# A change to a kernel

A Trainium2 kernel in raw Bass. Each change is traced through the code before it is run; then its result is given, and at the end why.

## The inputs

From the reference program:

~~~python
D_MODEL = 1024
BATCH = 1
SEQ = 256
DEPTH = 2
CHUNK = 64
WINDOW = 128
WINDOW_CHUNKS = WINDOW // CHUNK
EPS = 1e-6
NEG_INF = -1e30
N_Q_HEADS = 8
N_KV_HEADS = 2
HEAD_DIM = 64
ATTN_WIDTH = N_Q_HEADS * HEAD_DIM
KV_WIDTH = N_KV_HEADS * HEAD_DIM
GLA_HEADS = 4
GLA_WIDTH = D_MODEL - ATTN_WIDTH
GLA_HEAD_V = GLA_WIDTH // GLA_HEADS
GLA_KEY_WIDTH = GLA_WIDTH // 2
GLA_HEAD_K = GLA_KEY_WIDTH // GLA_HEADS
GATE_RANK = 16
GATE_TAU = 16.0
D_FF = 2816
IN_COLS = ATTN_WIDTH + 2 * KV_WIDTH + 2 * GLA_KEY_WIDTH + GLA_WIDTH + GATE_RANK + GLA_WIDTH
kernel_name = "hymba_swa_sink_gla_macaron"
_drawn_inputs = setup_inputs
def setup_inputs(seed: int = 0) -> dict:
    key = jax.random.key(seed)
    ks = jax.random.split(key, 24)
    nrm = lambda k, shape, scale: jax.random.normal(k, shape, jnp.float32) * scale
    gain = lambda k, shape: 1.0 + 0.02 * jax.random.normal(k, shape, jnp.float32)
    L, D, F = DEPTH, D_MODEL, D_FF
    return {
        "x": jax.random.normal(ks[0], (BATCH, SEQ, D), jnp.float32),
        "ffn1_norm": gain(ks[1], (L, D)),
        "ffn1_w_gate": nrm(ks[2], (L, D, F), D ** -0.5),
        "ffn1_w_up": nrm(ks[3], (L, D, F), D ** -0.5),
        "ffn1_w_down": nrm(ks[4], (L, F, D), F ** -0.5),
        "mix_norm": gain(ks[5], (L, D)),
        "w_in": nrm(ks[6], (L, D, IN_COLS), D ** -0.5),
        "attn_sinks": nrm(ks[7], (L, N_Q_HEADS), 0.5),
        "attn_out_norm": gain(ks[8], (L, ATTN_WIDTH)),
        "gla_gate_up": nrm(ks[9], (L, GATE_RANK, GLA_KEY_WIDTH), GATE_RANK ** -0.5),
        "gla_gate_bias": nrm(ks[10], (L, GLA_KEY_WIDTH), 0.1),
        "gla_out_norm": gain(ks[11], (L, GLA_HEAD_V)),
        "w_out": nrm(ks[12], (L, D, D), D ** -0.5),
        "ffn2_norm": gain(ks[13], (L, D)),
        "ffn2_w_gate": nrm(ks[14], (L, D, F), D ** -0.5),
        "ffn2_w_up": nrm(ks[15], (L, D, F), D ** -0.5),
        "ffn2_w_down": nrm(ks[16], (L, F, D), F ** -0.5),
        "final_norm": gain(ks[17], (D,)),
    }
def setup_inputs(seed=0):
    import zlib
    import numpy as np
    out = dict(_drawn_inputs(seed))
    spreads = {}
    factors = {'ffn1_norm': 3.634,
     'attn_out_norm': 13.384,
     'gla_gate_bias': 2.728,
     'gla_out_norm': 20.429,
     'ffn2_norm': 6.114,
     'final_norm': 8.248,
     'attn_sinks': 4.845}
    for name, (base, spread) in spreads.items():
        noise = np.random.default_rng([zlib.crc32(name.encode()), seed]).standard_normal(out[name].shape)
        drawn = base * np.exp(spread * noise) if base else spread * noise
        out[name] = __import__('jax').numpy.asarray(drawn.astype(out[name].dtype))
    for name, factor in factors.items():
        out[name] = (out[name] * factor).astype(out[name].dtype)
    return out
~~~

## The kernel

This version passes the check below. Parts that the changes do not touch are left out, as marked.

~~~python
from contextlib import ExitStack
import concourse.bass as bass
from concourse import mybir
F32 = mybir.dt.float32
F32R = mybir.dt.float32r
I32 = mybir.dt.int32
ALU = mybir.AluOpType
ACT = mybir.ActivationFunctionType
AX = mybir.AxisListType
P = 128
SEQ = 256
D = 1024
DEPTH = 2
KT = D // P
TT = SEQ // P
FF = 2816
UC = 256
GROUPS = FF // UC
FT = UC // P
CHUNK = 64
NCH = SEQ // CHUNK
HEADS = 8
HD = 64
GH = 4
DK = 64
RANK = 16
TAU = 16.0
EPS = 1e-6
SLOT = KT * UC
WIDE = UC + RANK
# ... lines 31 to 34 left out
G_BIAS = G_ATT + 4
G_GLA = G_BIAS + 2
G_SINK = G_GLA + 1
G_UP = G_SINK + HEADS
NPAR = G_UP + 256
SEEN = 320
K_DIST, K_MASK, K_ID = 0, SEEN, SEEN + P
# ... lines 42 to 53 left out
(M_KV, M_V1, M_Q0, M_Q1, M_QG, M_KG, M_V0, M_R0, M_R1, M_WO) = range(10)
PAIRED = [M_Q0, M_Q1, M_WO, M_WO + 1, M_WO + 2]
BLOCKS = ((1, 64, 192), (0, 256, 128))
ST = 1
# ... lines 58 to 60 left out
RS = 8
# ... lines 62 to 64 left out
def trunk(nc, xt, par_d, gain0_d, cst_d, fg, fu, fd, w_in, w_out, out):
    ctx = ExitStack()
    with ctx:
        def sb(name, shape, dt=F32):
            return ctx.enter_context(nc.sbuf_tensor(name, shape, dt))
        def sem(name):
            return ctx.enter_context(nc.semaphore(name))
        raw = sb("raw", [P, 3, KT * WIDE])
        whi = sb("whi", [P, 3, KT * WIDE], F32R)
# ... lines 74 to 80 stand in the diff
        sq = sb("sq", [P, KT, SEQ])
        sqsum = sb("sqsum", [P, SEQ])
        sqsum_a = sb("sqsum_a", [P, SEQ])
        par = sb("par", [P, NPAR])
        gain0 = sb("gain0", [P, KT])
        cst = sb("cst", [P, NCST])
        ones = sb("ones", [P, P])
        unread = sb("unread", [P, 2])
        keep = sb("keep", [P, SEQ])
        rs_a = sb("rs_a", [P, 8])
        rs_y = sb("rs_y", [P, 8])
        rcol = sb("rcol", [P, TT])
        rB = sb("rB", [P, SEQ])
        work = sb("work", [P, 4 * FT, SEQ])
        a32, s32, u32, h32 = (work[:, FT * i:FT * (i + 1), :] for i in range(4))
# ... lines 96 to 102 left out
        lr_tok = sb("lr_tok", [P, TT, RANK])
        glr = sb("glr", [RANK, SEQ])
        va = sb("va", [P, TT, P])
# ... lines 106 to 112 left out
        qe = sb("qe", [P, 2, SEQ])
# ... lines 114 to 117 left out
        S = sb("S", [P, HEADS, 3 * P])
        PT = sb("PT", [P, HEADS, 3 * P])
        nm = sb("nm", [P, HEADS, 2])
        ds = sb("ds", [P, HEADS, 2])
        es = sb("es", [P, HEADS, 2])
        L = sb("L", [P, HEADS, 2])
        Lt = sb("Lt", [P, HEADS, 2])
        Li = sb("Li", [P, HEADS, 2])
        vg = sb("vg", [P, TT, 4 * P])
        AT = sb("AT", [P, 8, P])
# ... lines 128 to 134 stand in the diff
        ps = [ctx.enter_context(nc.psum_tensor(f"ps{i}", [P, 512], F32)) for i in range(8)]
        acc = [ps[4 + i][:, :].rearrange("p (m t) -> p m t", m=2) for i in range(4)]
        def tiles(bank):
            return ps[bank][:, :].rearrange("p (m t) -> p m t", m=2)
        def split_views(slot, width, halves):
            r, h, lo = raw[:, slot, 0:width], whi[:, slot, 0:width], wlo[:, slot, 0:width]
            if halves:
                r = r.rearrange("p (h n c) -> p h n c", h=2, c=HD)
                h, lo = (w.rearrange("p (n h c) -> p h n c", h=2, c=HD) for w in (h, lo))
            return r, h, lo
        ident = cst[:, K_ID:K_ID + P]
# ... lines 146 to 163 left out
        unit_done = sem("unit_done")
# ... lines 165 to 173 left out
        rs_step = sem("rs_step")
        eps_in = sem("eps_in")
# ... lines 176 to 181 left out
        z_ev, gate_act, lg_done, la_done, b_done, bd_done = (
            sem(n) for n in ("z_ev", "gate_act", "lg_done", "la_done", "b_done", "bd_done"))
        eb_done, enb_done, eend_done = sem("eb_done"), sem("enb_done"), sem("eend_done")
        qg_ev, qe_done, kg_ev, ke_done, kend_done = (
            sem(n) for n in ("qg_ev", "qe_done", "kg_ev", "ke_done", "kend_done"))
        sc_ps, S_ev, max_done, soft_step, nm_done, ds_done = (
            sem(n) for n in ("sc_ps", "S_ev", "max_done", "soft_step", "nm_done", "ds_done"))
        exp_done, es_done, inv_step, pn_done = (
            sem(n) for n in ("exp_done", "es_done", "inv_step", "pn_done"))
# ... lines 191 to 201 stand in the diff
        s_out = sem("stored")
        block = ctx.enter_context(nc.Block())
        def first_piece(q, u, ks, signal):
            w, c = ((fg[0], 0), (fu[0], 0), (fg[0], UC), (fu[0], UC))[u]
            q.dma_start(raw[:, u % 3, ks[0] * UC:(ks[-1] + 1) * UC].rearrange("p (k c) -> p k c", k=len(ks)),
                        w[0, ks[0] * P:(ks[-1] + 1) * P, c:c + UC].rearrange("(k p) c -> p k c", p=P)
                        ).then_inc(signal, 16)
        @block.sync
        def _(sp):
            def load(slot, turn, src, width, shape):
                sp.wait_ge(lo_done, 3 * turn + slot - 2)
                sp.sem_inc(waits_met, 1)
                dst = raw[:, slot, 0:width]
                if shape:
                    dst = dst.rearrange(*shape[0], **shape[1])
                sp.dma_start(dst, src).then_inc(loaded[slot], 16)
            by_k = (("p (k c) -> p k c",), dict(k=KT))
            by_f = (("p (k c) -> p k c",), dict(k=FT))
            def up_unit(w, l, g):
                return w[bass.ds(l, 1), :, bass.ds(g * UC, UC)].rearrange("a (k p) c -> p (a k) c", p=P)
            def down_unit(w, l, g):
                return w[bass.ds(l, 1), bass.ds(g * UC, UC), :].rearrange("a (k p) c -> p (a k) c", p=P)
# ... lines 224 to 244 left out
            for l in range(DEPTH):
# ... lines 246 to 251 left out
                sp.dma_start(par[:, :], par_d[bass.ds(l, 1), :, :].rearrange("a p n -> p (a n)")).then_inc(s_par, 16)
# ... lines 253 to 257 left out
                cols = {M_KV: C_K, M_V1: C_VG + UC, M_QG: C_QG, M_KG: C_KG, M_V0: C_VG,
                        M_R0: C_RG, M_R1: C_RG + UC}
                for i in range(MU):
                    if i in cols:
                        n = WIDTH[i] // KT
                        src, shape = wi[:, :, cols[i]:cols[i] + n], by_k
                    elif i in PAIRED:
                        if i in (M_Q0, M_Q1):
                            c = C_Q + (i - M_Q0) * P
                            dst = raw[:, i % 3, 0:SLOT].rearrange("p (h k c) -> p h k c", h=2, k=KT)
                            halves = [(dst[:, h], wi[:, :, c + h * 4 * HD:c + h * 4 * HD + P]) for h in range(2)]
# ... lines 269 to 278 left out
                    else:
                        ks = WO_K[i - M_WO]
                        shape = (("p (k c) -> p k c",), dict(k=len(ks)))
                        src = w_out[bass.ds(l, 1), ks[0] * P:(ks[-1] + 1) * P, :].rearrange(
# ... lines 283 to 292 left out
            for n in (0, 1, 3):
                a, b = ENDS[n]
                sp.wait_ge(s_fin[n], 1)
                sp.dma_start(out[:, a:b, :], sq[:, a:b, :]).then_inc(s_out, 16)
            sp.wait_ge(s_out, 16 * len(ENDS))
        @block.tensor
        def _(pe):
# ... lines 300 to 314 left out
            def up(slot, turn, bank):
# ... lines 316 to 318 left out
                last.then_inc(unit_done, 1)
            def down(slot, turn, hb, first, alone=False):
# ... lines 321 to 326 left out
                last.then_inc(unit_done, 1)
            def finish(slot, turn, per_k, x_hi, x_lo, alone=False):
                split_ready(slot, turn)
                for m in range(KT):
# ... lines 331 to 333 left out
                    if m == KT - 1:
                        last.then_inc(unit_done, 1)
# ... lines 336 to 343 left out
            def spread(o, call, y, n):
                pe.wait_ge(rs_step, RS * (call + 1))
                for i in range(n):
                    last = pe.transpose(o[i // 4][:, i % 4 * P:(i % 4 + 1) * P], y[:, i:i + 1].to_broadcast([P, P]), ident)
                return last
            def spread_r(call, y):
                spread([ps[3][:, 256:512]], call, y, TT).then_inc(rb_ps, 1)
            def up_pairs(bank, slot, v):
# ... lines 352 to 359 left out
                last.then_inc(unit_done, 1)
# ... lines 361 to 369 left out
            def piece_lo(u, p, bank):
# ... lines 371 to 383 left out
                if p == LAST:
                    last.then_inc(unit_done, 1)
            def first_units():
# ... lines 387 to 410 left out
                last.then_inc(unit_done, 1)
            def begin_ffn(v, t):
# ... lines 413 to 418 left out
                up_tile(tiles(7)[:, 1, :], 1, 1).then_inc(unit_done, 1)
            def ffn(f, l):
# ... lines 421 to 425 left out
                else:
# ... lines 427 to 429 left out
                    up_tile(tiles(0)[:, 1, :], 2, 1).then_inc(unit_done, 1)
# ... lines 431 to 448 left out
            def project(i, t, o, between=None):
                slot, turn = i % 3, t + i // 3
                split_ready(slot, turn)
                for ft in range(FT):
                    last = up_tile(o[:, ft, :], slot, ft)
                    if ft == 0 and between:
                        between()
                last.then_inc(unit_done, 1)
            def project_tokens(i, t, outs, between=None):
                slot, turn = i % 3, t + i // 3
                split_ready(slot, turn)
                per = WIDTH[i] // KT
                for tt in range(TT):
                    for k in range(KT):
                        w_hi, w_lo = weights(slot, k, per, 0, per)
                        x = slice(tt * P, (tt + 1) * P)
                        last = three(outs[tt], xhi[:, k, x], xlo[:, k, x], w_hi, w_lo, k == 0, k == KT - 1)
                    if tt == 0 and between:
                        between()
                last.then_inc(unit_done, 1)
# ... lines 469 to 488 left out
            def mix(l):
# ... lines 490 to 510 left out
                for j in range(2):
                    last = pe.matmul(tiles(4)[:, j, :], par[0:RANK, G_UP + j * P:G_UP + (j + 1) * P], glr[:, :],
                                     start=True, stop=True, skip_group_check=True)
                last.then_inc(logit_ps, 1)
                project(M_Q1, t, tiles(0))
# ... lines 516 to 519 left out
                project(M_QG, t, tiles(1))
# ... lines 521 to 523 left out
                project(M_KG, t, tiles(2))
                for s in range(6, HEADS):
                    scores(s, l)
                project_tokens(M_V0, t, [ps[0][:, 0:UC], ps[0][:, UC:2 * UC]])
# ... lines 528 to 531 left out
                for j in range(2):
                    for tt in range(TT):
                        for h in (2 * j, 2 * j + 1):
                            b, c = DK * (h % 2), (2 * j + tt) * P
                            last = pe.matmul(ps[3 + h % 2][:, c:c + P], ke[b:b + DK, j, tt * P:(tt + 1) * P],
                                             qe[b:b + DK, j, tt * P:(tt + 1) * P],
                                             start=True, stop=True, skip_group_check=True)
                            if j == 1 and tt == TT - 1:
# ... lines 540 to 542 left out
                for j in range(2):
                    for tt in range(TT):
                        last = pe.transpose(ps[1][:, (2 * j + tt) * P:(2 * j + tt + 1) * P],
                                            kend[:, j, tt * P:(tt + 1) * P], ident)
# ... lines 547 to 549 left out
                for j in range(4):
                    bank = (7, 5)[j // 2]
                    pe.wait_ge(pt_ev, HEADS * l + max(2 * j + 2, (6, 7)[j // 2]))
                    for s in (2 * j, 2 * j + 1):
                        b = HD * (s % 2)
                        o = tiles(bank)[b:b + HD, j % 2, :]
                        pe.matmul(o[:, 0:P], va[:, 0, b:b + HD], PT[:, s, 2 * P:3 * P],
                                  start=True, stop=True, skip_group_check=True)
                        pe.matmul(o[:, P:2 * P], va[:, 0, b:b + HD], PT[:, s, 0:P],
                                  start=True, stop=False, skip_group_check=True)
                        last = pe.matmul(o[:, P:2 * P], va[:, 1, b:b + HD], PT[:, s, P:2 * P],
                                         start=False, stop=True, skip_group_check=True)
# ... lines 562 to 567 left out
                for c in range(3):
# ... lines 569 to 571 left out
                    for h in range(GH):
                        j, b, r = h // 2, DK * (h % 2), CHUNK * (c % 2)
                        o = ps[(6, 4, 6)[c]][b:b + DK, (c // 2 * 2 + j) * P:(c // 2 * 2 + j + 1) * P]
                        last = pe.matmul(o, ket[r:r + CHUNK, 2 * j + c // 2, b:b + DK],
                                         vg[r:r + CHUNK, c // 2, h * P:(h + 1) * P],
                                         start=True, stop=True, skip_group_check=True)
                last.then_inc(upd_ps, 1)
                def attention_sums():
                    pe.wait_ge(asum_done, ev)
                    for tt in range(TT):
# ... lines 582 to 620 stand in the diff
                    split_ready(slot, turn)
                    ks = WO_K[i - M_WO]
                    if ks[0] < 4:
                        pe.wait_ge(mlo_done, 4 * l + 1 + ks[0] // 2)
                    else:
                        pe.wait_ge(mlo_done, 4 * l + 3)
                    for n, k in enumerate(ks):
                        for m in range(KT):
                            w_hi, w_lo = weights(slot, n, D, m * P, P)
                            last = three(acc[m // 2][:, m % 2, :], w_hi, w_lo, mixhi[k], mixlo[k],
# ... lines 631 to 638 stand in the diff
            pe.sem_inc(unit_done, ST)
            pe.wait_ge(s_set, 1)
            for _ in range(WARM):
                pe.matmul(ps[3][:, 0:P], ones[:, :], ones[:, :], start=True, stop=True, skip_group_check=True)
            pe.wait_ge(s_set, SETS)
            for l in range(DEPTH):
                ffn(0, l)
                mix(l)
                begin_ffn(3 * l + 2, l * TURNS + FFN_TURN[1])
# ... lines 648 to 650 left out
            def column_sums(squares, first=False, last=False):
                for t in range(TT):
                    done = pe.matmul(ps[3][:, t:t + 1], squares[:, t * P:(t + 1) * P], ones[:, 0:1],
                                     start=first and t == 0, stop=last, skip_group_check=True)
                return done
            def tile_sums(m, **flags):
                pe.wait_ge(sq_done, 2 * (3 * DEPTH - 1) + (3 if m < 6 else m - 2))
                return column_sums(sq[:, m, :], **flags)
# ... lines 659 to 664 left out
            spread_r(5 * DEPTH, rs_y)
            spread([ps[0]], 5 * DEPTH, rs_y, TT).then_inc(rb_ps, 1)
        @block.scalar
        def _(act):
            def split_hi(slot, turn, width=SLOT, halves=False):
                act.wait_ge(loaded[slot], 16 * (turn if slot else turn - 1))
                act.wait_ge(unit_done, ST + 3 * turn + slot - 2)
                r, h, _ = split_views(slot, width, halves)
                nc.scalar.activation(h, r, ACT.Copy).then_inc(hi_done, 1)
            def first_hi(u, p):
                act.wait_ge(s_piece[u][p], 16)
                c = slice(FIRST[p][0] * UC, (FIRST[p][-1] + 1) * UC)
                nc.scalar.activation(whi[:, u, c], raw[:, u, c], ACT.Copy
                                     ).then_inc(hi_piece if p < LAST else hi_done, 1)
            def fourth_hi(p):
                act.wait_ge(s_fourth[p], 16)
                act.wait_ge(unit_done, ST + 1)
                c = slice(2 * p * UC, (2 * p + 2) * UC)
                nc.scalar.activation(whi[:, 0, c], raw[:, 0, c], ACT.Copy
                                     ).then_inc(hi_piece if p < KT // 2 - 1 else hi_done, 1)
            def gains(v, gain):
                for p in range(KT // 2):
                    act.wait_ge(resid_up, 4 * v + p + 1)
                    for m in (2 * p, 2 * p + 1):
                        nc.scalar.activation(xhi[:, m, :], resid[:, m, :], ACT.Copy,
                                             scale=gain[:, m:m + 1]).then_inc(xhi_done, 1)
            def squares():
                for half in range(2):
                    four = slice(4 * half, 4 * half + 4)
                    nc.scalar.activation(sq[:, four, :], resid[:, four, :], ACT.Square).then_inc(sq_done, 1)
            def silu(n):
                act.wait_ge(a_done, n + 1)
                nc.scalar.activation(s32[:, :, :], a32[:, :, :], ACT.Silu).then_inc(silu_done, 1)
            def h_hi(hb, n, turn=None):
                act.wait_ge(h_done, n + 1)
                if turn is not None:
                    act.wait_ge(unit_done, ST + 3 * turn + 2)
                nc.scalar.activation(hhi[hb][:, :, :], h32[:, :, :], ACT.Copy).then_inc(hhi_done, 1)
            def ffn(f, l, after):
# ... lines 704 to 706 left out
                nc.scalar.activation(unread[:, :], ones[:, 0:2], ACT.Silu).then_inc(table_in, 1)
# ... lines 708 to 723 left out
            def mix(l):
# ... lines 725 to 731 left out
                def v_out(i, outs):
                    act.wait_ge(unit_done, ST + 3 * t + i + 1)
                    h = UC * (i == M_V1)
                    for tt in range(TT):
                        nc.scalar.activation(vg[:, tt, h:h + UC], outs[tt], ACT.Copy, scale=rcol[:, tt:tt + 1]
# ... lines 737 to 740 left out
                act.wait_ge(rs_step, RS * (5 * l + 2))
                act.wait_ge(unit_done, ST + 3 * t + M_V1 + 1)
                for tt in range(TT):
                    nc.scalar.activation(lr_tok[:, tt, :], ps[1 + tt][:, UC:WIDE], ACT.Copy,
                                         scale=rcol[:, tt:tt + 1]).then_inc(lr_tok_ev, 1)
                v_out(M_V1, [ps[1][:, 0:UC], ps[2][:, 0:UC]])
                split_mix(4)
                act.wait_ge(vt_ps, ev)
                nc.scalar.copy(va[:, :, :].rearrange("p a b -> p (a b)"), ps[3][:, 0:2 * P]).then_inc(va_ev, 1)
                act.wait_ge(logit_ps, ev)
                for j in range(2):
                    nc.scalar.activation(z[:, j, :], tiles(4)[:, j, :], ACT.Identity,
                                         bias=par[:, G_BIAS + j:G_BIAS + j + 1]).then_inc(z_ev, 1)
# ... lines 754 to 757 left out
                nc.scalar.activation(az[:, :, :], az[:, :, :], ACT.Exp, scale=-1.0).then_inc(gate_act, 1)
# ... lines 759 to 762 left out
                nc.scalar.activation(eb[:, :, :], bb[:, :, :], ACT.Exp, scale=1.0 / TAU).then_inc(eb_done, 1)
                nc.scalar.activation(enb[:, :, :], bb[:, :, :], ACT.Exp, scale=-1.0 / TAU).then_inc(enb_done, 1)
                act.wait_ge(bd_done, ev)
                nc.scalar.activation(bd[:, :, :], bd[:, :, :], ACT.Exp, scale=1.0 / TAU).then_inc(eend_done, 1)
                split_mix(7)
                def exps(half):
                    act.wait_ge(nm_done, 2 * l + half + 1)
                    for s in range(4 * half, 4 * half + 4):
                        for tt, a, n in BLOCKS:
                            e = nc.scalar.activation(S[:, s, a:a + n], S[:, s, a:a + n], ACT.Exp,
                                                     bias=nm[:, s, tt:tt + 1], accum_out=L[:, s, tt:tt + 1])
# ... lines 774 to 777 left out
                def probs_out(s):
                    act.wait_ge(pt_ps, HEADS * l + s + 1)
                    nc.scalar.copy(PT[:, s, :], ps[5 + s % 3][:, 0:3 * P]).then_inc(pt_ev, 1)
# ... lines 781 to 783 left out
                for s in range(HEADS):
                    probs_out(s)
                act.wait_ge(ket_ps, ev)
                nc.scalar.copy(ket[:, :, :].rearrange("p a b -> p (a b)"), ps[1][:, :]).then_inc(ket_ev, 1)
                v_out(M_V0, [ps[0][:, 0:UC], ps[0][:, UC:2 * UC]])
                split_mix(9)
                for b in range(2):
                    act.wait_ge(pv_ps, 2 * l + b + 1)
                    nc.scalar.copy(at32[:, 2 * b:2 * b + 2, :], tiles((7, 5)[b])).then_inc(at_ev, 1)
# ... lines 793 to 820 stand in the diff
            act.wait_ge(s_set, SETS)
            nc.scalar.activation(unread[:, :], ones[:, 0:2], ACT.Copy).then_inc(table_in, 1)
            act.wait_ge(s_gain0, 16)
            for p, ks in enumerate(FIRST):
                act.wait_ge(s_x[p], 16)
                for m in ks:
                    nc.scalar.activation(xhi[:, m, :], resid[:, m, :], ACT.Copy,
                                         scale=gain0[:, m:m + 1]).then_inc(xhi_done, 1)
                for u in range(3):
                    first_hi(u, p)
                some = slice(ks[0], ks[-1] + 1)
                nc.scalar.activation(sq[:, some, :], resid[:, some, :], ACT.Square).then_inc(first_sq, 1)
            for p in range(KT // 2):
                fourth_hi(p)
            for l in range(DEPTH):
                t0 = l * TURNS
                def to_mixer():
# ... lines 838 to 840 left out
                    gains(3 * l + 1, par[:, G_MIX:G_MIX + KT])
# ... lines 842 to 846 left out
                gains(3 * l + 2, par[:, G_FFN2:G_FFN2 + KT])
                split_hi(2, t1)
                squares()
                def to_next():
                    if l < DEPTH - 1:
                        split_hi(0, t0 + TURNS)
                        split_hi(1, t0 + TURNS)
                        gains(3 * l + 3, par[:, G_NEXT:G_NEXT + KT])
# ... lines 855 to 858 left out
            def scaled(m):
                nc.scalar.activation(work[:, m, :], resid[:, m, :], ACT.Copy,
                                     scale=par[:, G_NEXT + m:G_NEXT + m + 1]).then_inc(scaled_done, 1)
            for p in range(KT // 2 - 1):
                act.wait_ge(resid_up, 4 * v + p + 1)
                nc.scalar.activation(sq[:, 2 * p:2 * p + 2, :], resid[:, 2 * p:2 * p + 2, :],
                                     ACT.Square).then_inc(sq_done, 1)
# ... lines 866 to 868 left out
            for m in (KT - 2, KT - 1):
                act.wait_ge(resid_up, 4 * v + m - 2)
                nc.scalar.activation(sq[:, m, :], resid[:, m, :], ACT.Square).then_inc(sq_done, 1)
# ... lines 872 to 874 left out
            nc.scalar.copy(rB[:, :], ps[0][:, 0:256]).then_inc(r_copied, 1)
            for n in (4, 2):
                a, b = ENDS[n]
                act.wait_ge(s_fin[n], 1)
                act.dma_start(out[:, a:b, :], sq[:, a:b, :]).then_inc(s_out, 16)
        @block.vector
        def _(dve):
            def split_lo(slot, turn, width=SLOT, halves=False):
                dve.wait_ge(hi_done, 3 * turn + slot + 1)
                r, h, lo = split_views(slot, width, halves)
                nc.vector.tensor_tensor(lo, r, h.bitcast(F32), ALU.subtract).then_inc(lo_done, 1)
            def gain_lo(v, m, gain):
                dve.wait_ge(xhi_done, KT * v + m + 1)
                nc.vector.scalar_tensor_tensor(out=xlo[:, m, :], in0=resid[:, m, :], scalar=gain[:, m:m + 1],
                                               in1=xhi[:, m, :].bitcast(F32), op0=ALU.mult, op1=ALU.subtract
# ... lines 890 to 906 left out
            def residual(v, last_unit, scale, gain):
                for p in range(KT // 2):
                    if p == 3 and gain is None:
                        for m in range(2):
# ... lines 911 to 913 left out
                            else:
                                dve.wait_ge(unit_done, ST + last_unit + 1)
                            nc.vector.scalar_tensor_tensor(out=x, in0=(acc[p] if m == 0 else tiles(2))[:, 0, :], scalar=scale,
                                                           in1=x, op0=ALU.mult, op1=ALU.add).then_inc(resid_up, 1)
# ... lines 918 to 920 left out
                    else:
                        dve.wait_ge(unit_done, ST + last_unit + 1)
                    x = resid[:, 2 * p:2 * p + 2, :]
                    nc.vector.scalar_tensor_tensor(out=x, in0=acc[p], scalar=scale, in1=x,
                                                   op0=ALU.mult, op1=ALU.add).then_inc(resid_up, 1)
# ... lines 926 to 931 left out
            def rsqrt(call, s, n, count, y):
                base, a = RS * call, rs_a[:, 0:n]
                scale = 0.375 * count ** 0.5
                def then(k, ins):
                    ins.then_inc(rs_step, 1)
                    if k < RS:
                        dve.wait_ge(rs_step, base + k)
# ... lines 939 to 959 left out
            def sum_squares(v, steps):
                dve.wait_ge(sq_done, 2 * v)
                nc.vector.tensor_tensor(flat(0, 4), flat(0, 4), flat(4, 8), ALU.add).then_inc(sum_step, 1)
                dve.wait_ge(sum_step, steps + 1)
                nc.vector.tensor_tensor(flat(0, 2), flat(0, 2), flat(2, 4), ALU.add).then_inc(sum_step, 1)
                dve.wait_ge(sum_step, steps + 2)
                add_eps(sqsum[:, :], sq[:, 0, :], sq[:, 1, :], D).then_inc(sqsum_done, 1)
            def norm_b(v):
                dve.wait_ge(rb_ps, v + 1)
                nc.vector.tensor_copy(rB[:, :], ps[3][:, 256:512]).then_inc(rb_done, 1)
            def r_tiles(n):
                return rB[:, :].unsqueeze(1).to_broadcast([P, n, SEQ])
            def gate_out(n, unit, bank=0):
                dve.wait_ge(unit_done, ST + unit + 1)
                nc.vector.tensor_tensor(a32[:, :, :], tiles(bank), r_tiles(2), ALU.mult).then_inc(a_done, 1)
            def up_out(n, unit, bank=1):
                dve.wait_ge(unit_done, ST + unit + 1)
                nc.vector.tensor_tensor(u32[:, :, :], tiles(bank), r_tiles(2), ALU.mult).then_inc(u_done, 1)
                dve.wait_ge(u_done, n + 1)
                dve.wait_ge(silu_done, n + 1)
                nc.vector.tensor_tensor(h32[:, :, :], s32[:, :, :], u32[:, :, :], ALU.mult).then_inc(h_done, 1)
            def h_lo(hb, n):
                dve.wait_ge(hhi_done, n + 1)
                nc.vector.tensor_tensor(hlo[hb][:, :, :], h32[:, :, :], hhi[hb][:, :, :].bitcast(F32),
                                        ALU.subtract).then_inc(hlo_done, 1)
# ... lines 985 to 1015 left out
            def mix(l):
# ... lines 1017 to 1021 left out
                def done(i):
                    dve.wait_ge(unit_done, ST + 3 * t + i + 1)
# ... lines 1024 to 1030 left out
                nc.vector.tensor_tensor(kv[:, :, :], tiles(0), r_tiles(2), ALU.mult).then_inc(kv_ev, 1)
                split_mix(4)
                dve.wait_ge(lr_ps, ev)
                nc.vector.tensor_copy(glr[:, :], ps[3][0:RANK, 0:SEQ]).then_inc(lr_ev, 1)
# ... lines 1035 to 1052 left out
                nc.vector.scalar_tensor_tensor(out=la[:, :, :], in0=z[:, :, :], scalar=0.0, in1=az[:, :, :],
                                               op0=ALU.min, op1=ALU.subtract).then_inc(la_done, 1)
                dve.wait_ge(la_done, ev)
                for j in range(2):
                    nc.vector.tensor_tensor_scan(bb[:, j, :], keep[:, :], la[:, j, :], 0.0,
                                                 ALU.mult, ALU.add).then_inc(b_done, 1)
# ... lines 1059 to 1065 left out
                sink = par[:, G_SINK:G_SINK + HEADS].unsqueeze(2).to_broadcast([P, HEADS, 2])
                def maxima(half):
                    h = slice(4 * half, 4 * half + 4)
                    n = 2 * l + half
                    dve.wait_ge(S_ev, HEADS * l + 4 * half + 4)
                    for tt, a, w in BLOCKS:
                        nc.vector.tensor_reduce(mx[:, h, tt:tt + 1], S[:, h, a:a + w], AX.X, ALU.max
# ... lines 1073 to 1076 left out
                    nc.vector.tensor_scalar(nm[:, h, :], mx[:, h, :], -1.0, None, ALU.mult).then_inc(nm_done, 1)
                    nc.vector.tensor_tensor(ds[:, h, :], sink[:, h, :], mx[:, h, :], ALU.subtract
                                            ).then_inc(ds_done, 1)
                def normalised(half):
                    h = slice(4 * half, 4 * half + 4)
                    n = 2 * l + half
                    dve.wait_ge(es_done, n + 1)
                    nc.vector.tensor_tensor(Lt[:, h, :], L[:, h, :], es[:, h, :], ALU.add).then_inc(inv_step, 1)
# ... lines 1085 to 1087 left out
                    for s in range(4 * half, 4 * half + 4):
                        for tt, a, w in BLOCKS:
                            e = nc.vector.tensor_scalar(S[:, s, a:a + w], S[:, s, a:a + w], Li[:, s, tt:tt + 1],
                                                        None, ALU.mult)
                        e.then_inc(pn_done, 1)
                done(M_QG)
                nc.vector.scalar_tensor_tensor(out=qe[:, :, :], in0=tiles(1), scalar=DK ** -0.5, in1=r_tiles(2),
                                               op0=ALU.mult, op1=ALU.mult).then_inc(qg_ev, 1)
# ... lines 1096 to 1100 left out
                nc.vector.tensor_tensor(qe[:, :, :], qe[:, :, :], eb[:, :, :], ALU.mult).then_inc(qe_done, 1)
                split_mix(7)
                done(M_KG)
                nc.vector.tensor_tensor(kg[:, :, :], tiles(2), r_tiles(2), ALU.mult).then_inc(kg_ev, 1)
# ... lines 1105 to 1109 left out
                nc.vector.tensor_tensor(ke[:, :, :], kg[:, :, :], enb[:, :, :], ALU.mult).then_inc(ke_done, 1)
                dve.wait_ge(eend_done, ev)
                nc.vector.tensor_tensor(kend[:, :, :], kg[:, :, :], bd[:, :, :], ALU.mult).then_inc(kend_done, 1)
                normalised(0)
                normalised(1)
                for b in range(2):
                    dve.wait_ge(A_ps, 2 * l + b + 1)
                    dve.sem_inc(waits_met, 1)
                    nc.vector.copy_predicated(AT[:, 4 * b:4 * b + 4, :], mask.unsqueeze(1).to_broadcast([P, 4, P]),
                                              ps[3 + b][:, :].rearrange("p (a t) -> p a t", a=4)).then_inc(A_ev, 1)
                split_mix(8)
                dve.wait_ge(upd_ps, ev)
                upd = [ps[(6, 4, 6)[c]][:, c // 2 * 2 * P:(c // 2 + 1) * 2 * P].rearrange("p (j n) -> p j n", j=2)
                       for c in range(3)]
                nc.vector.tensor_copy(Sta[:, 0, :, :], upd[0]).then_inc(st_done, 1)
                for c in (1, 2):
                    dve.wait_ge(st_done, 5 * l + 2 * c - 1)
                    for j in range(2):
                        new = upd[c][:, j, :]
                        last_token = (c + 1) * CHUNK - 1
                        nc.vector.scalar_tensor_tensor(out=Sta[:, c, j, :], in0=Sta[:, c - 1, j, :],
                                                       scalar=eb[:, j, last_token:last_token + 1], in1=new,
                                                       op0=ALU.mult, op1=ALU.add).then_inc(st_done, 1)
                dve.wait_ge(asq_done, 2 * ev)
                nc.vector.tensor_tensor(flat(0, 2), flat(0, 2), flat(2, 4), ALU.add).then_inc(sum_step, 1)
                dve.wait_ge(sum_step, 7 * l + 6)
                add_eps(sqsum_a[:, :], sq[:, 0, :], sq[:, 1, :], 512).then_inc(asum_done, 1)
# ... lines 1137 to 1144 stand in the diff
                        e = nc.vector.scalar_tensor_tensor(out=at32[:, j, :], in0=at32[:, j, :],
                                                           scalar=par[:, G_ATT + j:G_ATT + j + 1],
# ... lines 1147 to 1181 stand in the diff
            nc.vector.memset(AT[:, :, :], 0.0).then_inc(s_set, 1)
            nc.vector.memset(keep[:, :], 1.0).then_inc(s_keep, 1)
            dve.wait_ge(s_keep, 1)
            nc.vector.memset(keep[:, :].rearrange("p (c t) -> p c t", c=NCH)[:, :, 0:1], 0.0).then_inc(s_set, 1)
            nc.vector.memset(S[:, :, 0:64], 0.0).then_inc(s_set, 1)
            dve.wait_ge(s_set, SETS)
            dve.wait_ge(s_gain0, 16)
            for p, ks in enumerate(FIRST):
                dve.wait_ge(s_x[p], 16)
# ... lines 1191 to 1194 left out
                if p >= 2:
# ... lines 1196 to 1198 left out
                    nc.vector.tensor_tensor(flat(0, 2), flat(0, 2), flat(ks[0], ks[-1] + 1), ALU.add
                                            ).then_inc(sum_step, 1)
            dve.wait_ge(sum_step, 3)
            add_eps(sqsum[:, :], sq[:, 0, :], sq[:, 1, :], D).then_inc(sqsum_done, 1)
            dve.sem_inc(resid_up, KT // 2)
            dve.wait_ge(s_cst, 16)
            for l in range(DEPTH):
                t0 = l * TURNS
                t1 = t0 + FFN_TURN[1]
                def to_mixer():
                    split_lo(0, t0 + MIX_TURN, WIDTH[0])
                    dve.wait_ge(s_par, 16 * (l + 1))
                    residual(3 * l + 1, 3 * (t0 + MIX_TURN) - 1, 0.5, par[:, G_MIX:G_MIX + KT])
                    split_lo(1, t0 + MIX_TURN, WIDTH[1])
                def to_next():
                    if l < DEPTH - 1:
                        split_lo(0, t0 + TURNS)
                        residual(3 * l + 3, 3 * (t0 + TURNS) - 1, 0.5, par[:, G_NEXT:G_NEXT + KT])
# ... lines 1217 to 1222 left out
                residual(3 * l + 2, 3 * t1 - 1, 1.0, par[:, G_FFN2:G_FFN2 + KT])
# ... lines 1224 to 1230 left out
            add_eps(sqsum[:, :], sq[:, 2, :], sq[:, 3, :], D).then_inc(sqsum_done, 1)
            dve.wait_ge(ss_done, v + 1)
            rsqrt(5 * DEPTH, ps[3][:, 0:TT], TT, D, rs_y[:, 0:TT])
            dve.wait_ge(rb_ps, v + 1)
            dve.wait_ge(scaled_done, KT)
            for n, (a, b) in enumerate(ENDS[:-1]):
                nc.vector.tensor_tensor(sq[:, a:b, :], work[:, a:b, :],
                                        ps[3][:, 256:512].unsqueeze(1).to_broadcast([P, b - a, SEQ]),
                                        ALU.mult).then_inc(s_fin[n], 1)
        @block.gpsimd
        def _(pool):
            def add(o, a, b):
                return nc.gpsimd.tensor_tensor(o, a, b, ALU.add)
            def flat(a, b):
                return sq[:, a:b, :].rearrange("p m t -> p (m t)")
            pool.wait_ge(sq_done, 2 * (3 * DEPTH - 1) + 2)
            add(flat(2, 4), flat(0, 2), flat(2, 4)).then_inc(sqsum_done, 1)
# ... lines 1248 to 1251 left out
            nc.gpsimd.tensor_tensor(sq[:, a:b, :], work[:, a:b, :],
                                    rB[:, :].unsqueeze(1).to_broadcast([P, b - a, SEQ]), ALU.mult
                                    ).then_inc(s_fin[len(ENDS) - 1], 1)
def _layouts(a):
    import numpy as np
    def tiles(g):
        return np.ascontiguousarray(g.reshape(-1, P).T)
    x = np.ascontiguousarray(a["x"][0].T.reshape(KT, P, SEQ).transpose(1, 0, 2))
    par = np.zeros((DEPTH, P, NPAR), np.float32)
# ... lines 1261 to 1274 left out
    for tt, a, n in BLOCKS:
# ... lines 1276 to 1284 left out
def kernel(**inputs):
# ... lines 1286 to 1289 left out
    x, par, gain0 = _layouts(a)
# ... lines 1291 to 1302 left out
~~~

## The check

Each version is built for the chip and then run in the instruction-level simulator with its race detector on. The run must end, and the outputs must be finite and agree with the reference within bounds. A version can fail by a data race, a semaphore race, a deadlock, NaN or inf, wrong values, a read of memory that it has not written, or a refusal by the build. The simulator fills memory that was never written with NaN and refuses most reads of bytes that still belong to an earlier tile.

## Change 1, to the kernel above

~~~diff
--- before.py
+++ after.py
@@ -74,7 +74,7 @@
         wlo = sb("wlo", [P, 3, KT * WIDE], F32R)
         resid = sb("resid", [P, KT, SEQ])
         rs_v = sb("rs_v", [P, 8])
-        sb("rs_gap", [P, 8])
+        osum = sb("osum", [P, 8])
         sb("gap_x", [P, 96])
         xhi = sb("xhi", [P, KT, SEQ], F32R)
         xlo = sb("xlo", [P, KT, SEQ], F32R)
@@ -128,7 +128,9 @@
         Sta = sb("Sta", [P, 3, 2, P])
         sg = sb("sg", [P, 4, SEQ])
         at32 = work[:, 0:4, :]
-        o32 = work[:, 4:8, :]
+        o_tok = work[:, 4:8, :].rearrange("p (t a) c -> p t (a c)", t=TT)
+        o_sq = sq[:, 4:8, :].rearrange("p (t a) c -> p t (a c)", t=TT)
+        sg_tok = sg[:, :, :].rearrange("p (t a) c -> p t (a c)", t=TT)
         at_parts = h_parts[:, :, :, :].rearrange("p (a b) f t -> p a (b f) t", a=2)
         mixhi = [at_parts[:, 0, k, :] for k in range(4)] + [xhi[:, k, :] for k in range(4, KT)]
         mixlo = [at_parts[:, 1, k, :] for k in range(4)] + [xlo[:, k, :] for k in range(4, KT)]
@@ -191,11 +193,10 @@
         ket_ps, ket_ev, pt_ps, pt_ev, pv_ps, at_ev = (
             sem(n) for n in ("ket_ps", "ket_ev", "pt_ps", "pt_ev", "pv_ps", "at_ev"))
         v_ev, A_ps, A_ev, upd_ps, st_done = (sem(n) for n in ("v_ev", "A_ps", "A_ev", "upd_ps", "st_done"))
-        rg_ev, sg_done, o_ps, o_ev, og_done = (sem(n) for n in ("rg_ev", "sg_done", "o_ps", "o_ev", "og_done"))
+        sg_done, o_ps, og_done, og_ps = (sem(n) for n in ("sg_done", "o_ps", "og_done", "og_ps"))
         asq_done, asum_done, ass_done, rA_ps = (
             sem(n) for n in ("asq_done", "asum_done", "ass_done", "rA_ps"))
-        osq_done, oss_done, rG_ps = (
-            sem(n) for n in ("osq_done", "oss_done", "rG_ps"))
+        osq_done = sem("osq_done")
         am_done, mhi_done, mlo_done = sem("am_done"), sem("mhi_done"), sem("mlo_done")
         scaled_done = sem("scaled_done")
         s_fin = [sem(f"fin{p}") for p in range(len(ENDS))]
@@ -582,39 +583,26 @@
                         last = pe.matmul(ps[3][:, tt:tt + 1], sqsum_a[:, tt * P:(tt + 1) * P], ones[:, 0:1],
                                          start=True, stop=True, skip_group_check=True)
                     last.then_inc(ass_done, 1)
-                project(M_R0, t, tiles(0), attention_sums)
-                def o_tile(h):
-                    return tiles(1 + h % 2)[:, h // 2, :]
+                project_tokens(M_R0, t, [ps[0][:, 0:UC], ps[0][:, UC:2 * UC]], attention_sums)
+                def o_tile(tt, h):
+                    return ps[1 + tt][:, h * P:(h + 1) * P]
                 pe.wait_ge(kg_ev, ev)
-                for h in range(GH):
-                    j = h // 2
-                    for tt in range(TT):
-                        pe.matmul(o_tile(h)[:, tt * P:(tt + 1) * P], vg[:, tt, h * P:(h + 1) * P],
-                                  AT[:, 4 * (h % 2) + 2 * j + tt, :],
-                                  start=(h < 2 and tt == 0), stop=False, skip_group_check=True)
+                for tt in range(TT):
+                    for h in range(GH):
+                        pe.matmul(o_tile(tt, h), AT[:, 4 * (h % 2) + 2 * (h // 2) + tt, :], vg[:, tt, h * P:(h + 1) * P],
+                                  start=h == 0, stop=False, skip_group_check=True)
                 spread([ps[3][:, 256:512]], 5 * l + 2, rs_y, TT).then_inc(rA_ps, 1)
                 pe.wait_ge(st_done, 5 * ev)
-                for j in range(2):
-                    for c in range(1, NCH):
-                        for h in (2 * j, 2 * j + 1):
-                            b = DK * (h % 2)
-                            last = pe.matmul(o_tile(h)[:, c * CHUNK:(c + 1) * CHUNK], Sta[b:b + DK, c - 1, j, :],
-                                             qe[b:b + DK, j, c * CHUNK:(c + 1) * CHUNK],
-                                             start=False, stop=True, skip_group_check=True)
-                            if j == 1 and c == NCH - 1:
-                                last.then_inc(o_ps, 1)
-                def gla_sums():
-                    pe.wait_ge(am_done, 4 * l + 2)
-                    for h in (0, 2, 1, 3):
-                        if h < 2:
-                            pe.wait_ge(osq_done, 2 * l + h + 1)
-                        for tt in range(TT):
-                            last = pe.matmul(ps[3][:, 2 * h + tt:2 * h + tt + 1],
-                                             sq[:, 4 + h, tt * P:(tt + 1) * P], ones[:, 0:1],
-                                             start=True, stop=True, skip_group_check=True)
-                    last.then_inc(oss_done, 1)
-                pe.wait_ge(rg_ev, 2 * l + 1)
-                project(M_R1, t, tiles(0), gla_sums)
+                for cs in ((1,), (2, 3)):
+                    for h in range(GH):
+                        j, b = h // 2, DK * (h % 2)
+                        for c in cs:
+                            r = CHUNK * (c % 2)
+                            last = pe.matmul(o_tile(c // 2, h)[r:r + CHUNK, :], qe[b:b + DK, j, c * CHUNK:(c + 1) * CHUNK],
+                                             Sta[b:b + DK, c - 1, j, :], start=False, stop=True, skip_group_check=True)
+                    last.then_inc(o_ps, 1)
+                pe.wait_ge(sg_done, 4 * l + 2)
+                project_tokens(M_R1, t, [ps[0][:, 0:UC], ps[0][:, UC:2 * UC]])
                 pe.wait_ge(at_ev, 2 * ev)
                 for i in range(M_WO, MU - 1):
                     slot, turn = i % 3, t + i // 3
@@ -631,8 +619,13 @@
                                          k == 0 and m % 2 == 0, False)
                     last.then_inc(unit_done, 1)
                     if i == M_WO + 1:
-                        pe.wait_ge(o_ev, 2 * ev)
-                        spread([ps[1], ps[2]], 5 * l + 3, rs_y, 8).then_inc(rG_ps, 1)
+                        pe.wait_ge(og_done, 2 * ev)
+                        for h in range(GH):
+                            for tt in range(TT):
+                                last = pe.transpose(ps[3 * (h // 2)][:, (h % 2 * TT + tt) * P:(h % 2 * TT + tt + 1) * P],
+                                                    o_tok[:, tt, h * P:(h + 1) * P], ident)
+                            if h % 2:
+                                last.then_inc(og_ps, 1)
                 pe.wait_ge(mlo_done, 4 * ev)
                 i, ks = MU - 1, WO_K[-1]
                 finish(i % 3, t + i // 3, D, [mixhi[k] for k in ks], [mixlo[k] for k in ks])
@@ -793,28 +786,32 @@
                     act.wait_ge(at_ev, 2 * l + b + 1)
                     nc.scalar.activation(sq[:, 2 * b:2 * b + 2, :], at32[:, 2 * b:2 * b + 2, :],
                                          ACT.Square).then_inc(asq_done, 1)
-                def mixed_hi(dst, src):
-                    nc.scalar.activation(dst, src, ACT.Copy).then_inc(mhi_done, 1)
+                def gate_out(i):
+                    act.wait_ge(unit_done, ST + 3 * t + i + 1)
+                    c = UC * (i == M_R1)
+                    for tt in range(TT):
+                        nc.scalar.activation(sg_tok[:, tt, c:c + UC], ps[0][:, tt * UC:(tt + 1) * UC], ACT.Silu,
+                                             scale=rcol[:, tt:tt + 1]).then_inc(sg_done, 1)
                 split_mix(10)
-                act.wait_ge(rg_ev, 2 * l + 1)
-                nc.scalar.activation(sg[:, 0:2, :], sg[:, 0:2, :], ACT.Silu).then_inc(sg_done, 1)
+                gate_out(M_R0)
                 for b in range(2):
-                    act.wait_ge(am_done, 4 * l + b + 1)
-                    mixed_hi(at_parts[:, 0, 2 * b:2 * b + 2, :], at32[:, 2 * b:2 * b + 2, :])
-                for b in range(2):
-                    act.wait_ge(o_ps, 2 * l + b + 1)
-                    nc.scalar.copy(o32[:, b:4:2, :], tiles(1 + b)).then_inc(o_ev, 1)
-                    act.wait_ge(o_ev, 2 * l + b + 1)
-                    nc.scalar.activation(sq[:, 4 + b:8:2, :], o32[:, b:4:2, :],
-                                         ACT.Square).then_inc(osq_done, 1)
+                    act.wait_ge(am_done, 2 * l + b + 1)
+                    nc.scalar.activation(at_parts[:, 0, 2 * b:2 * b + 2, :], at32[:, 2 * b:2 * b + 2, :], ACT.Copy
+                                         ).then_inc(mhi_done, 1)
+                for tt in range(TT):
+                    act.wait_ge(o_ps, 2 * l + tt + 1)
+                    for h in range(GH):
+                        e = nc.scalar.activation(o_sq[:, tt, h * P:(h + 1) * P], ps[1 + tt][:, h * P:(h + 1) * P],
+                                                 ACT.Square, accum_out=osum[:, GH * tt + h:GH * tt + h + 1])
+                    e.then_inc(osq_done, 1)
                 split_mix(11)
-                act.wait_ge(rg_ev, 2 * ev)
-                nc.scalar.activation(sg[:, 2:4, :], sg[:, 2:4, :], ACT.Silu).then_inc(sg_done, 1)
+                gate_out(M_R1)
                 split_mix(12)
                 split_mix(13)
                 for b in range(2):
-                    act.wait_ge(am_done, 4 * l + b + 3)
-                    mixed_hi(xhi[:, 4 + 2 * b:6 + 2 * b, :], o32[:, 2 * b:2 * b + 2, :])
+                    act.wait_ge(og_ps, 2 * l + b + 1)
+                    nc.scalar.activation(xhi[:, 4 + 2 * b:6 + 2 * b, :], tiles(3 * b), ACT.Copy,
+                                         scale=par[:, G_GLA:G_GLA + 1]).then_inc(mhi_done, 1)
                 split_mix(14)
             for p in range(QUEUED):
                 first_piece(act, 0, FIRST[p], s_piece[0][p])
@@ -1137,8 +1134,6 @@
                 split_mix(9)
                 dve.wait_ge(ass_done, ev)
                 rsqrt(5 * l + 2, ps[3][:, 0:TT], TT, 512, rs_y[:, 0:TT])
-                done(M_R0)
-                nc.vector.tensor_tensor(sg[:, 0:2, :], tiles(0), r_tiles(2), ALU.mult).then_inc(rg_ev, 1)
                 dve.wait_ge(rA_ps, ev)
                 for b in range(2):
                     for j in (2 * b, 2 * b + 1):
@@ -1147,35 +1142,34 @@
                                                            in1=ps[3][:, 256:512], op0=ALU.mult, op1=ALU.mult)
                     e.then_inc(am_done, 1)
                 split_mix(10)
-                def mixed_lo(b, dst, src, hi):
-                    dve.wait_ge(mhi_done, 4 * l + b + 1)
-                    nc.vector.tensor_tensor(dst, src, hi.bitcast(F32), ALU.subtract
-                                            ).then_inc(mlo_done, 1)
                 for b in range(2):
                     two = slice(2 * b, 2 * b + 2)
-                    mixed_lo(b, at_parts[:, 1, two, :], at32[:, two, :], at_parts[:, 0, two, :])
-                dve.wait_ge(oss_done, ev)
-                nc.vector.tensor_scalar(rs_v[:, :], ps[3][:, 0:8], EPS * P, None, ALU.add).then_inc(eps_in, 1)
+                    dve.wait_ge(mhi_done, 4 * l + b + 1)
+                    nc.vector.tensor_tensor(at_parts[:, 1, two, :], at32[:, two, :], at_parts[:, 0, two, :].bitcast(F32),
+                                            ALU.subtract).then_inc(mlo_done, 1)
+                dve.wait_ge(osq_done, 2 * ev)
+                nc.vector.tensor_scalar(rs_v[:, :], osum[:, :], EPS * P, None, ALU.add).then_inc(eps_in, 1)
                 dve.wait_ge(eps_in, ev)
                 rsqrt(5 * l + 3, rs_v[:, :], 8, P, rs_y[:, 0:8])
-                done(M_R1)
-                nc.vector.tensor_tensor(sg[:, 2:4, :], tiles(0), r_tiles(2), ALU.mult).then_inc(rg_ev, 1)
                 split_mix(11)
-                dve.wait_ge(sg_done, 2 * ev)
-                nc.vector.scalar_tensor_tensor(out=o32[:, :, :].rearrange("p a b -> p (a b)"),
-                                               in0=o32[:, :, :].rearrange("p a b -> p (a b)"),
-                                               scalar=par[:, G_GLA:G_GLA + 1],
-                                               in1=sg[:, :, :].rearrange("p a b -> p (a b)"),
-                                               op0=ALU.mult, op1=ALU.mult).then_inc(og_done, 1)
+                dve.wait_ge(rs_step, RS * (5 * l + 4))
+                dve.wait_ge(sg_done, 4 * ev)
+                for tt in range(TT):
+                    for h in range(GH):
+                        c = slice(h * P, (h + 1) * P)
+                        e = nc.vector.scalar_tensor_tensor(out=o_tok[:, tt, c], in0=ps[1 + tt][:, c],
+                                                           scalar=rs_y[:, GH * tt + h:GH * tt + h + 1],
+                                                           in1=sg_tok[:, tt, c], op0=ALU.mult, op1=ALU.mult)
+                    e.then_inc(og_done, 1)
                 split_mix(12)
-                dve.wait_ge(og_done, ev)
-                dve.wait_ge(rG_ps, ev)
                 for b in range(2):
-                    o = o32[:, 2 * b:2 * b + 2, :]
-                    nc.vector.tensor_tensor(o, o, tiles(1 + b), ALU.mult).then_inc(am_done, 1)
-                for b in range(2):
-                    two = slice(4 + 2 * b, 6 + 2 * b)
-                    mixed_lo(2 + b, xlo[:, two, :], o32[:, 2 * b:2 * b + 2, :], xhi[:, two, :])
+                    dve.wait_ge(mhi_done, 4 * l + b + 3)
+                    for f in range(2):
+                        m = 4 + 2 * b + f
+                        e = nc.vector.scalar_tensor_tensor(out=xlo[:, m, :], in0=tiles(3 * b)[:, f, :],
+                                                           scalar=par[:, G_GLA:G_GLA + 1],
+                                                           in1=xhi[:, m, :].bitcast(F32), op0=ALU.mult, op1=ALU.subtract)
+                    e.then_inc(mlo_done, 1)
                 split_mix(13)
                 split_mix(14)
             nc.vector.memset(ones[:, :], 1.0).then_inc(s_set, 1)
~~~

### Trace

1. Hunks in order.
   - `rs_gap` becomes `osum` [P,8].
   - `o32` becomes the views `o_tok` (work 4:8), `o_sq` (sq 4:8) and `sg_tok`.
   - Semaphores `rg_ev`, `o_ev`, `oss_done` and `rG_ps` go; `og_ps` comes.
   - PE: R0 and R1 are projected token-major into ps[0]. GLA outputs are token-major in ps[1] and ps[2]. Eight transposes go to ps[0] and ps[3].
   - ACT: Silu straight from ps[0], squares with `accum_out` into `osum`, `xhi` from banks 0 and 3.
   - DVE: rsqrt from `osum`, gating from ps[1+tt], `xlo` from banks 0 and 3.

2. Shapes of the new GLA product. Old: out[v,t] from lhsT `vg`, rhs `AT`. New: lhsT `AT[:, 4*(h%2)+2*(h//2)+tt, :]`, rhs `vg[:, tt, h*P:...]`, giving out[t,v]. For h=3, tt=1 the index is 4+2+1=7, the old one. State part: lhsT `qe[b:b+DK, j, c*64:...]`, rhs `Sta[b:b+DK, c-1, j, :]`, giving 64 tokens by 128. Chunk 1 lands in ps[1] partitions 64–127; chunks 2 and 3 in ps[2] at 0–63 and 64–127. Chunk 0 has no earlier state. The values agree.

3. Do the accumulation bits survive? `start=h == 0` clears the bank on all four quadrants once. Heads 1 to 3 find clear bits in their columns and overwrite; the state matmuls have `start=False` and add. The bits are set in every quadrant by the K=128 matmuls. Sums are right.

4. Are simultaneous TensorE writes legal in those banks? For `cs=(1,)`: h=0 has b=0, so operands sit on partitions 0–63 (upper row tile); output `o_tile(0,0)[64:128]` is ps[1], columns 0–127. The next instruction, h=1, has b=64, so it uses row tile 64–127; output is ps[1], partitions 64–127, columns 128–255. Same bank, same quadrants, different row tiles. h=2 returns to row 0 and h=3 to row 64, all in ps[1]. No wait stands between them.

5. The Trainium skill's PSUM page says column tiles may share a bank, but different row tiles may not access it at the same time, that software must order them, and that such writes raise a collision or give silently wrong sums. Does in-order issue close it? The TensorE page says matmuls on different row groups run concurrently, about 4 ns apart, with ordered ends; each streams 128 columns, so the writes overlap. Disjoint columns do not help: the rule is by bank and quadrant.

6. Did the removed code have the same pattern? It used `o_tile(h)` = `tiles(1 + h % 2)`: even heads (b=0) in bank 1, odd heads (b=64) in bank 2. Each row tile had its own bank. Other printed K=64 products keep this: the scores of GLA use `ps[3 + h % 2]` with b=DK*(h%2), and the updates use `(6, 4, 6)[c]` with r=CHUNK*(c%2), so r=0 has bank 6 and r=64 has bank 4. The new layout alone drops the separation. For `cs=(2,3)` it recurs in ps[2]: h=0, c=3 (row 0, partitions 64–127), then h=1, c=2 (row 64, partitions 0–63), then c=3 on partitions 64–127, overlapping the earlier head's quadrants within two instructions. This is a PSUM bank conflict on every pass.

7. Remaining places: ps[0]. R1 waits `sg_done` 4l+2, which is both R0 Silus. The transposes into ps[0] wait `og_done` 2ev, behind DVE's `sg_done` 4*ev, so R1's readers are finished.

8. ps[3]: its upper half held the spread for rA, read by the `am_done` operations. ACT waits `am_done` 2l+b+1, DVE waits the resulting `mhi_done`, and `og_done` follows. The second pair of transposes is therefore ordered after that read. While ACT reads bank 0 after `og_ps` 2l+1, PE writes bank 3.

9. ps[1] and ps[2] readers. ACT squares wait `o_ps` 2l+tt+1: tile 0 is read while PE writes bank 2. DVE gates after `osq_done` 2*ev, so ACT has left both banks.

10. Is rsqrt's last write seen by the scalar read? `then` does not wait at k=8, but `dve.wait_ge(rs_step, RS * (5 * l + 4))` does; for l=0 that is 32, four calls of eight. `osum` has all eight columns written (GH*tt+h from 0 to 7) before `osq_done`; `rs_v` is covered by `eps_in`.

11. Counts. `am_done` is now 2 per layer, with waits 2l+1 and 2l+2. `mhi_done` and `mlo_done` stay 4 per layer. `sg_done` is 4, `og_done`, `og_ps` and `osq_done` are 2. Each has one incrementing engine, which meets the printed waits.

12. Deadlock? Unit R1 is 8. ACT issues split 10, R0's Silu, split 11 (after unit 8), R1's Silu, split 12 (after unit 9), split 13 (after unit 10), then waits `og_ps`. DVE reaches `og_done` after split 11, needing no later unit. PE does its transposes after unit 10. No cycle appears in the printed lines.

13. xhi and xlo overwrites: R1 reads them as weights, but the transposes follow R1 in PE's completion order and `og_ps` follows those. Each DVE instruction has one PSUM tensor, the rest in SBUF; legal. `G_GLA` is per feature, which after the transpose is the partition, so the gain is right.

14. Weighing: values, counts and handshakes hold. The fault met first is in the state matmuls, where adjacent heads on row tiles 0 and 64 write the same bank and quadrants with nothing between them. It is forecast as a bank conflict in layer 0. The doubt is whether the detector models TensorE against itself.

Verdict before the run: it fails with a data race (chance of passing: 36 in 100).

### Result

The version failed with a data race.

~~~text
PsumBankConflict: PSUM bank conflict (core 0): PE WRITE(ps1) and the earlier PE WRITE(ps1) both use PSUM bank 1, partitions 64-95, and nothing orders them: the earlier instruction is PE instruction #2099 and engine PE is only synchronized with PE instructions through #2064. PSUM collision: two Tensor Engine matmuls from different row tiles (stationary operands at SBUF partitions 0 and 64, tiling mode 64x64) write the same PSUM bank quadrant (partitions 64-127 and 64-127) without ordering. The PE array runs different row tiles of one tiling mode concurrently; on trn2 this is NRT error 1004 (PSUM_COLLISION) at 4 or more fp32 columns per matmul and silently wrong sums at 1-2 columns.
Prior Instruction I-1513 :  PE Matmult wait:S[st_done]>=5 out=[dt.float32@ps1_set+32768:[[512, 64], [1, 128]]] in=[dt.float32@Sta_set:[[768, 64], [1, 128]], dt.float32@qe_set+64:[[512, 64], [1, 64]]] start_tensor_calc=False stop_tensor_calc=True tile_size=(64, 64) tile_position=(0, 64) 
Current Instruction I-1514 :  PE Matmult out=[dt.float32@ps1_set+32896:[[512, 64], [1, 128]]] in=[dt.float32@Sta_set+49152:[[768, 64], [1, 128]], dt.float32@qe_set+32832:[[512, 64], [1, 64]]] start_tensor_calc=False stop_tensor_calc=True tile_size=(64, 64) tile_position=(64, 64) 
~~~

## Trying a fix

Steps 4 to 6 found it. I-1513 is h=0, c=1: Sta and qe from partition 0, output ps1, partitions 64-127. I-1514 is h=1: operands at partition 64, ps1 128 columns on, same quadrants. The message's "only synchronized through #2064" confirms that queue order does not count for these two matmuls on different row tiles. One cure is to give each row tile its own bank.

~~~diff
--- before.py
+++ after.py
@@ -139,4 +139,7 @@
         def tiles(bank):
             return ps[bank][:, :].rearrange("p (m t) -> p m t", m=2)
+        def o_tile(tt, h):
+            c = (2 * (h // 2) + tt) * P
+            return ps[1 + h % 2][:, c:c + P]
         def split_views(slot, width, halves):
             r, h, lo = raw[:, slot, 0:width], whi[:, slot, 0:width], wlo[:, slot, 0:width]
@@ -585,17 +588,15 @@
                     last.then_inc(ass_done, 1)
                 project_tokens(M_R0, t, [ps[0][:, 0:UC], ps[0][:, UC:2 * UC]], attention_sums)
-                def o_tile(tt, h):
-                    return ps[1 + tt][:, h * P:(h + 1) * P]
                 pe.wait_ge(kg_ev, ev)
                 for tt in range(TT):
                     for h in range(GH):
                         pe.matmul(o_tile(tt, h), AT[:, 4 * (h % 2) + 2 * (h // 2) + tt, :], vg[:, tt, h * P:(h + 1) * P],
-                                  start=h == 0, stop=False, skip_group_check=True)
+                                  start=(h < 2 and tt == 0), stop=False, skip_group_check=True)
                 spread([ps[3][:, 256:512]], 5 * l + 2, rs_y, TT).then_inc(rA_ps, 1)
                 pe.wait_ge(st_done, 5 * ev)
-                for cs in ((1,), (2, 3)):
-                    for h in range(GH):
+                for odd in range(2):
+                    for h in (odd, odd + 2):
                         j, b = h // 2, DK * (h % 2)
-                        for c in cs:
+                        for c in range(1, NCH):
                             r = CHUNK * (c % 2)
                             last = pe.matmul(o_tile(c // 2, h)[r:r + CHUNK, :], qe[b:b + DK, j, c * CHUNK:(c + 1) * CHUNK],
@@ -799,9 +800,10 @@
                     nc.scalar.activation(at_parts[:, 0, 2 * b:2 * b + 2, :], at32[:, 2 * b:2 * b + 2, :], ACT.Copy
                                          ).then_inc(mhi_done, 1)
-                for tt in range(TT):
-                    act.wait_ge(o_ps, 2 * l + tt + 1)
-                    for h in range(GH):
-                        e = nc.scalar.activation(o_sq[:, tt, h * P:(h + 1) * P], ps[1 + tt][:, h * P:(h + 1) * P],
-                                                 ACT.Square, accum_out=osum[:, GH * tt + h:GH * tt + h + 1])
+                for odd in range(2):
+                    act.wait_ge(o_ps, 2 * l + odd + 1)
+                    for h in (odd, odd + 2):
+                        for tt in range(TT):
+                            e = nc.scalar.activation(o_sq[:, tt, h * P:(h + 1) * P], o_tile(tt, h),
+                                                     ACT.Square, accum_out=osum[:, GH * tt + h:GH * tt + h + 1])
                     e.then_inc(osq_done, 1)
                 split_mix(11)
@@ -1158,5 +1160,5 @@
                     for h in range(GH):
                         c = slice(h * P, (h + 1) * P)
-                        e = nc.vector.scalar_tensor_tensor(out=o_tok[:, tt, c], in0=ps[1 + tt][:, c],
+                        e = nc.vector.scalar_tensor_tensor(out=o_tok[:, tt, c], in0=o_tile(tt, h),
                                                            scalar=rs_y[:, GH * tt + h:GH * tt + h + 1],
                                                            in1=sg_tok[:, tt, c], op0=ALU.mult, op1=ALU.mult)
~~~

Even heads, row tile 0, now write only ps[1], and odd heads, row tile 64, only ps[2]; each bank holds four blocks of 128 columns, exactly 512. The first product in each bank alone starts it. The state products run by parity, so o_ps still marks a finished bank before ACT squares it. Counts and the osum columns stay. The remaining risk is a hidden fault later, in the transposes or in semaphore order around left-out lines. Chance of passing: 85 in 100.

The patched version passed the check.

The run confirms that one bank per row tile ends the conflict, with counts and values in order; the patched version was not run on a chip. It cures the fault and adds no wait. ACT's squares of one bank may still overlap the matmuls into the other, now by head parity: the first `o_ps` follows six state matmuls instead of four. The token-major layout is kept. No other printed place needs mending.

## Why change 1 failed

The deciding rule stands on the Trainium skill's PSUM page: different row tiles must not write one bank and quadrant at the same time, and software has to order them. Disjoint columns do not help. Before the change, `tiles(1 + h % 2)` protected these products with one bank per row tile.

A chip would meet the fault too: the page reports error 1004 at four or more fp32 columns, and 128 are written here.

The trace in hindsight. Steps 4 and 5 decided it, and they hold. Step 6 correctly found what had protected the old layout.

Step 13 is too wide in "Each DVE instruction has one PSUM tensor": the changed `rs_v` addition reads `osum` and has none, nor has the `at_parts` subtraction. Its legality finding still stands.

Step 8's "second pair of transposes" is loose: heads 2 and 3 give four transposes into ps[3], and the ordering it finds for them still stands.

Steps 10 and 12 lean on the left-out part of `rsqrt` and the left-out body of `split_mix`. The result settles the doubt in step 14: the detector does check TensorE writes against each other. The recurrence with `cs=(2, 3)` in ps[2], from step 6, was not reported by the run, which stopped at ps[1]; the patched version lacks it.

To carry over. When a change regroups matmul outputs among PSUM banks and the contraction covers at most 64 partitions, so that matmuls can run on different row tiles, list each matmul's row tile beside its bank and quadrants. Unordered writes from different row tiles into one bank and quadrant can collide, even in disjoint columns.
